# A change to a kernel

A Trainium2 kernel in raw Bass for eight cores. Each change is traced through the code before it is run; then its result is given, and at the end why.

## The inputs

From the reference program:

~~~python
D_MODEL = 1024
BATCH = 16
SEQ = 2048
DEPTH = 1
SB_HEADS = 8
SB_HEAD_DIM = 64
MLA_HEADS = 8
MLA_NOPE_DIM = 64
MLA_ROPE_DIM = 32
MLA_V_DIM = 64
Q_LORA_RANK = 384
KV_LORA_RANK = 256
D_FF = 2816
CONV_WIDTH = 3
BLOCK_Q = 128
ROPE_BASE = 10000.0
EPS = 1e-6
SB_WIDTH = SB_HEADS * SB_HEAD_DIM
MLA_WIDTH = MLA_HEADS * MLA_V_DIM
MIX_WIDTH = SB_WIDTH + MLA_WIDTH
IN_COLS = 3 * SB_WIDTH + Q_LORA_RANK + KV_LORA_RANK + MLA_ROPE_DIM
MLA_QK_DIM = MLA_NOPE_DIM + MLA_ROPE_DIM
def setup_inputs(seed: int = 0) -> dict:
    key = jax.random.key(seed)
    ks = jax.random.split(key, 20)
    f32 = jnp.float32
    def nrm(k, shape, fan_in):
        return jax.random.normal(k, shape, f32) * (fan_in ** -0.5)
    def gain(k, shape):
        return 1.0 + 0.02 * jax.random.normal(k, shape, f32)
    x = jax.random.normal(ks[0], (BATCH, SEQ, D_MODEL), f32)
    offset = jax.random.randint(ks[1], (BATCH, 1), 0, 1024, dtype=jnp.int32)
    positions = (jnp.arange(SEQ, dtype=jnp.int32)[None, :] + offset).astype(jnp.int32)
    return {
        "x": x,
        "positions": positions,
        "g_mix": gain(ks[2], (DEPTH, D_MODEL)),
        "w_in": nrm(ks[3], (DEPTH, D_MODEL, IN_COLS), D_MODEL),
        "g_cq": gain(ks[4], (DEPTH, Q_LORA_RANK)),
        "w_uq": nrm(ks[5], (DEPTH, Q_LORA_RANK, MLA_HEADS * MLA_QK_DIM), Q_LORA_RANK),
        "g_ckv": gain(ks[6], (DEPTH, KV_LORA_RANK)),
        "w_ukv": nrm(ks[7], (DEPTH, KV_LORA_RANK, MLA_HEADS * (MLA_NOPE_DIM + MLA_V_DIM)), KV_LORA_RANK),
        "g_sb_out": gain(ks[8], (DEPTH, SB_WIDTH)),
        "g_mla_out": gain(ks[9], (DEPTH, MLA_WIDTH)),
        "w_out": nrm(ks[10], (DEPTH, MIX_WIDTH, D_MODEL), MIX_WIDTH),
        "g_ffn": gain(ks[11], (DEPTH, D_MODEL)),
        "w_up": nrm(ks[12], (DEPTH, D_MODEL, 2 * D_FF), D_MODEL),
        "conv_w": nrm(ks[13], (DEPTH, CONV_WIDTH, 2 * D_FF), CONV_WIDTH),
        "conv_b": 0.01 * jax.random.normal(ks[14], (DEPTH, 2 * D_FF), f32),
        "w_down": nrm(ks[15], (DEPTH, D_FF, D_MODEL), D_FF),
        "g_final": gain(ks[16], (D_MODEL,)),
    }
~~~

## The kernel

This version passes the check below. Parts that the changes do not touch are left out, as marked.

~~~python
import contextlib
import math
import numpy as np
import ml_dtypes
import concourse.bass as bass
import concourse.mybir as mybir
from concourse.bass_utils import run_bass_kernel_spmd
F32 = mybir.dt.float32
BF16 = mybir.dt.bfloat16
I32 = mybir.dt.int32
U8 = mybir.dt.uint8
AF = mybir.ActivationFunctionType
ALU = mybir.AluOpType
D = 1024
NCORES = 8
EPS = 1e-6
DFF = 2816
NJ = DFF // 128
SB_SCALE = 64 ** -0.5
MLA_SCALE = 96 ** -0.5
TWO_PI = 2.0 * math.pi
CW1 = 6.28125
CW2 = TWO_PI - CW1
PI_SAFE = 3.1415925
WSLOTS = 6
WCOLS = 8 * 256
class Arena:
    def __init__(self, ap, limit):
        self.ap, self.off, self.limit = ap, 0, limit
    def take(self, shape, dt):
        esz = {F32: 4, BF16: 2, I32: 4}[dt]
        free = 1
        for s in shape[1:]:
            free *= s
        nbytes = (free * esz + 31) // 32 * 32
        assert self.off + nbytes <= self.limit, ("arena overflow", self.off, nbytes, self.limit)
        v = self.ap[:, self.off:self.off + free * esz].bitcast(dt)
        self.off += nbytes
        if len(shape) == 3:
            v = v.rearrange("p (a b) -> p a b", a=shape[1])
        elif len(shape) == 4:
            v = v.rearrange("p (a b c) -> p a b c", a=shape[1], b=shape[2])
        return v
class Banks:
    def __init__(self):
        self.taken = [0] * 8
        self.filled = [0] * 8
        self.at = {}
    def use(self, key, bank, takers=1):
        self.filled[bank] += 1
        before = self.taken[bank]
        self.taken[bank] += takers
        self.at[key] = (bank, before, self.filled[bank], self.taken[bank])
class Tally:
    def __init__(self):
        self.n, self.at = 0, {}
    def add(self, key):
        self.n += 1
        self.at[key] = self.n
def build_program(S, NSEQ):
    NB = S // 128
    NT = S // 512
    NU = NSEQ * NT
    assert S % 512 == 0
    nc = bass.Bass("TRN2", target_bir_lowering=False, dynamic_dma_scratch_size=2048)
    def din(name, shape, dt):
        return nc.dram_tensor(name, list(shape), dt, kind="ExternalInput").ap()
    def scratch(name, shape):
        return nc.dram_tensor(name, list(shape), BF16).ap()
# ... lines 70 to 87 left out
    out_d = nc.dram_tensor("out", [NSEQ, S, D], F32, kind="ExternalOutput").ap()
# ... lines 89 to 91 left out
    WC = {"ca": 8 * 208, "cb": 2048, "in": 2048, "uq": 3 * 384, "ukv": 2 * 1024, "out": 2048, "up": 2048}
    def wcols(group, row):
        if group == "dn":
            return 6 * 256 if row % 3 == 2 else WCOLS
        return WC[group]
# ... lines 97 to 100 left out
    def sb_pieces(T):
        return [(pair, hh, kb, max(0, (kb - 4 * T) * 128))
                for pair in range(4) for kb in range(4 * T + 3, -1, -1) for hh in range(2)]
    def ml_pieces(T):
        return [(h, kb, max(0, (kb - 4 * T) * 128)) for h in range(8) for kb in range(4 * T + 3, -1, -1)]
    SBP = [sb_pieces(T) for T in range(NT)]
    MLP = [ml_pieces(T) for T in range(NT)]
    def lags(t, n, k):
        return [t - lag if 0 <= t - lag < n else None for lag in range(k)]
    COST = {"tr": 480, "c": 2240, "ctr": 300, "qk": 1720, "v": 1760, "mA": 920, "mC": 480, "otr": 480,
            "op": 1760, "htr": 480, "ug": 1720, "uv": 1720, "dn": 2400, "norm": 500, "on": 500, "hn": 500, "en": 500, "mB": 500}
    def y_mp(u):
        st = [] if 0 <= u < NU else [("none", -1, 0)] * 25
        for t in range(8 + 2 if 0 <= u < NU else 0):
            if 0 <= t - 1 < 8:
                st.append(("mB", u, t - 1))
            if 0 <= t - 2 < 8:
                st.append(("mC", u, t - 2))
            if t < 8:
                st.append(("mA", u, t))
        return st + [("mstore", u, 0)]
    def y_up(u):
        st = []
        for j in range(NJ + 1):
            if j < NJ:
                st.append(("ug", u, j))
            if j:
                st.append(("cv", u, j - 1))
            if j < NJ:
                st += [("uv", u, j), ("cg", u, j)]
            if j:
                st.append(("gt", u, j - 1))
        return st
    def y_dense(u):
        n, p, d = u + 1, u - 1, u - 2
        m = u if u else -1
        st = [("xload", n, 0), ("xload", n, 1), ("mA", m, 0), ("qn", n, 0), ("dn", d, 0), ("mB", m, 0), ("mA", m, 1), ("norm", n, 0),
              ("xload", n, 2), ("qn", n, 1), ("dn", d, 1), ("mB", m, 1), ("mC", m, 0), ("mA", m, 2), ("tr", n, 0), ("norm", n, 1),
              ("xload", n, 3), ("qn", n, 2), ("mB", m, 2), ("mC", m, 1), ("mA", m, 3), ("dn", d, 2), ("norm", n, 2), ("mB", m, 3),
              ("mC", m, 2), ("mA", m, 4), ("tr", n, 1), ("qn", n, 3), ("mB", m, 4), ("mC", m, 3), ("mA", m, 5), ("dn", d, 3),
              ("norm", n, 3), ("mB", m, 5), ("mC", m, 4), ("mA", m, 6), ("tr", n, 2), ("mB", m, 6), ("mC", m, 5), ("mA", m, 7),
              ("tr", n, 3), ("mB", m, 7), ("mC", m, 6), ("mC", m, 7), ("mstore", m, 0)]
        st += [("dn", d, 4), ("dn", d, 5), ("dn", d, 6), ("dn", d, 7), ("dn", d, 8), ("c", n, 0), ("dn", d, 9), ("c", n, 1), ("ctr", n, 0),
               ("dn", d, 10), ("c", n, 2), ("ctr", n, 1), ("dn", d, 11), ("c", n, 3), ("ctr", n, 2), ("krope", n, 0), ("qo", p, 0),
               ("on", p, 0), ("ctr", n, 3), ("dn", d, 12), ("dn", d, 13), ("qe", d, 0), ("dn", d, 14), ("en", d, 0), ("qe", d, 1),
               ("otr", p, 0), ("dn", d, 15), ("en", d, 1), ("qe", d, 2), ("qo", p, 1), ("en", d, 2), ("qe", d, 3), ("qk", n, 4),
               ("en", d, 3), ("on", p, 1), ("qo", p, 2)]
        st += [("xl", p, i) for i in range(4)]
        st += [("qk", n, 5), ("otr", p, 1), ("on", p, 2), ("qo", p, 3), ("qk", n, 6), ("otr", p, 2), ("on", p, 3), ("qk", n, 7),
               ("kstore", n, 0), ("op", p, 0), ("otr", p, 3), ("op", p, 1), ("qk", n, 0), ("op", p, 2), ("op", p, 3), ("qk", n, 1),
               ("op", p, 4), ("op", p, 5), ("qk", n, 2), ("qh", p, 0), ("op", p, 6), ("hn", p, 0), ("qh", p, 1), ("qk", n, 3),
               ("op", p, 7), ("htr", p, 0), ("hn", p, 1), ("qh", p, 2), ("v", n, 0), ("htr", p, 1), ("hn", p, 2), ("qh", p, 3), ("v", n, 1),
               ("htr", p, 2), ("hn", p, 3), ("v", n, 2), ("htr", p, 3), ("v", n, 3), ("vstore", n, 0)]
        return [it for it in st if 0 <= it[1] < NU]
    def y_tail():
        p, d = NU - 1, NU - 2
        st = [("dn", d, 0), ("qo", p, 0), ("dn", d, 1), ("qo", p, 1), ("on", p, 0), ("dn", d, 2), ("on", p, 1), ("otr", p, 0), ("dn", d, 3), ("qo", p, 2),
              ("otr", p, 1), ("dn", d, 4), ("on", p, 2), ("qo", p, 3), ("dn", d, 5), ("on", p, 3), ("otr", p, 2), ("dn", d, 6), ("otr", p, 3)]
        st += [("dn", d, i) for i in range(7, 14)]
        st += [("qe", d, 0), ("dn", d, 14), ("en", d, 0), ("xl", p, 0), ("qe", d, 1), ("dn", d, 15), ("en", d, 1), ("xl", p, 1), ("qe", d, 2),
               ("en", d, 2), ("xl", p, 2), ("qe", d, 3), ("en", d, 3), ("xl", p, 3)]
        st += [("op", p, i) for i in range(5)]
        st += [("qh", p, 0), ("op", p, 5), ("hn", p, 0), ("qh", p, 1), ("op", p, 6), ("htr", p, 0), ("hn", p, 1), ("qh", p, 2), ("op", p, 7),
               ("htr", p, 1), ("hn", p, 2), ("qh", p, 3), ("htr", p, 2), ("hn", p, 3), ("htr", p, 3)]
        last = [("dn", p, i) for i in range(13)]
        for i in range(4):
            last += [("qe", p, i), ("en", p, i)] + ([("dn", p, 13 + i)] if i < 3 else [])
        return st + y_up(p) + last
    def y_first():
        mp = y_mp(0)
        st = [("tab", 0, 0)] + [("xload", 0, i) for i in range(4)]
        st += [("qn", 0, 0), ("qn", 0, 1), ("norm", 0, 0), ("tr", 0, 0), ("norm", 0, 1), ("qn", 0, 2), ("tr", 0, 1),
               ("norm", 0, 2), ("qn", 0, 3), ("tr", 0, 2), ("norm", 0, 3), ("c", 0, 0), ("tr", 0, 3), ("c", 0, 1),
               ("ctr", 0, 0), ("c", 0, 2), ("ctr", 0, 1), ("c", 0, 3), ("ctr", 0, 2), ("qk", 0, 4), ("ctr", 0, 3),
               ("qk", 0, 5), ("krope", 0, 0), ("qk", 0, 6), ("qk", 0, 7), ("kstore", 0, 0)]
        st += [("v", 0, i) for i in range(4)] + [("vstore", 0, 0)] + mp[:3]
        for oc in range(4):
            st += [("qk", 0, oc)] + mp[3 + 5 * oc:8 + 5 * oc]
        return st + mp[23:]
    def woven(xs, ys):
        def placed(items, cost):
            total = sum(cost) or 1
            at, out = 0, []
            for it, c in zip(items, cost):
                out.append(((at + c / 2) / total, it))
                at += c
            return out
        px = placed(xs, [it[3] for it in xs])
        py = placed(ys, [COST.get(it[0], 1) for it in ys])
        return [it for _, it in sorted(px + py, key=lambda p: p[0])]
    def x_sb(u):
        p = SBP[u % NT]
        out = []
        for t in range(len(p) + 4):
            f = 512 - p[min(t, len(p) - 1)][3]
            out += [("sa", u, t, f), ("sb", u, t, 3 * f)]
        return out
    def x_ml(u):
        p = MLP[u % NT]
        out = []
        for t in range(len(p) + 2):
            f = 512 - p[min(t, len(p) - 1)][2]
            out += [("ma", u, t, f), ("mb", u, t, f)]
        return out
    ORDER = y_first()
    BEFORE = len(ORDER)
# ... lines 207 to 209 left out
    AFTER = len(ORDER)
    ORDER += y_tail()
    def on_scalar(kind, u, i):
        turn = {"mC": u, "qo": u + 1, "otr": u + 1, "qh": u + 1, "htr": u + 1}.get(kind, u - 1)
        light = turn < 0 or turn >= NU or turn % NT < 2
        return kind in ("c", "qe") or light and (kind in ("qn", "qo", "qh") or i % 2 == 0)
    RSTD = {"norm": "qn", "on": "qo", "hn": "qh", "en": "qe", "c": "c"}
# ... lines 217 to 220 left out
    TRN = {"norm": "tr", "on": "otr", "hn": "htr"}
# ... lines 222 to 227 left out
    def ybank(key, takers=1):
        nonlocal ny
        bank = 5 + ny % 3 if BEFORE <= place < AFTER else ny % 8
        if place < BEFORE:
            early[bank] = key
        bk.use(key, bank, takers)
        ny += 1
    def slab(item, group, row, end):
        slab_no.setdefault(item, []).append(len(slab_end))
        slab_end.append(end)
        slab_src.append((group, row))
    for place, it in enumerate(ORDER):
        kind, u, i = it[0], it[1], it[2]
        b, T = divmod(u, NT)
# ... lines 242 to 311 left out
                slab(it, "in", 4, (u, "v", 3))
                slab(it, "in", 5, (u, "v", 3))
            ybank((u, "v", i))
        elif kind == "mA":
            if i == 0:
                slab(it, "uq", 0, (u, "mq", 6))
                slab(it, "uq", 1, (u, "mq", 7))
                slab(it, "ukv", 0, (u, "mkv", 7))
            ybank((u, "mq", i))
            ybank((u, "mkv", i))
        elif kind == "mB":
            kcp_c.add((u, i))
        elif kind == "mC":
            ybank((u, "mtr", i))
        elif kind == "op":
            if i % 4 == 0:
                slab(it, "out", i // 2, (u, "op", i + 3))
                slab(it, "out", i // 2 + 1, (u, "op", i + 3))
            ybank((u, "op", i))
# ... lines 331 to 343 left out
    at = bk.at
    NW = len(slab_end)
# ... lines 346 to 351 left out
    with contextlib.ExitStack() as es:
        def sbt(name, shape, dt):
            return es.enter_context(nc.sbuf_tensor(name, list(shape), dt))
        def sem(name):
            return es.enter_context(nc.semaphore(name))
        ARENA_BYTES = 221 * 1024 + 512
        arena = Arena(sbt("arena", [128, ARENA_BYTES], U8), ARENA_BYTES)
# ... lines 359 to 364 left out
        cos_t = [arena.take([128, NB, 16], F32) for _ in range(NSEQ)]
        sin_t = [arena.take([128, NB, 16], F32) for _ in range(NSEQ)]
# ... lines 367 to 387 left out
        LKS = [arena.take([128, 512], BF16) for _ in range(4)]
# ... lines 389 to 393 left out
        vmst4 = vmst.rearrange("p h (a d) -> p h a d", a=4)
# ... lines 395 to 398 left out
        x1 = arena.take([128, 4, D], F32)
        hT = arena.take([128, 8, 512], BF16)
        hF = arena.take([128, 8, 512], BF16)
        xn = [arena.take([128, D], BF16) for _ in range(2)]
        cn = [arena.take([128, 640], BF16) for _ in range(2)]
        cT = arena.take([128, 5, 512], BF16)
        qtm = [arena.take([128, 4, 96], BF16) for _ in range(2)]
        ktm = [arena.take([128, 4, 96], BF16) for _ in range(2)]
        qr = arena.take([128, 4, 32], F32)
        rq = [arena.take([128, 4, 16], F32) for _ in range(4)]
        gT_flat = arena.take([128, NJ * 512], BF16)
        gT = gT_flat.rearrange("p (a b) -> p a b", a=NJ)
        cgv = [arena.take([128, 2, 514], F32) for _ in range(2)]
        cg, cv = ([t_[:, half, :] for t_ in cgv] for half in range(2))
        th = [arena.take([128, 512], F32) for _ in range(2)]
        junk = th[1].bitcast(BF16)
        hc = arena.take([128, 2 * NJ, 2], F32)
        rec = [arena.take([128, 4], F32) for _ in range(4)]
        tmp = gT_flat.bitcast(F32)
# ... lines 418 to 423 left out
        banks = [es.enter_context(nc.psum_tensor("pb%d" % i, [128, 512], F32)) for i in range(8)]
# ... lines 425 to 434 left out
        l_v = [sem("l_v%d" % i) for i in range(2)]
        l_xt = [sem("l_xt%d" % i) for i in range(2)]
        l_x1 = [sem("l_x1_%d" % i) for i in range(4)]
        st_k, st_v, st_km, st_vm = sem("st_k"), sem("st_v"), sem("st_km"), sem("st_vm")
        st_y = [sem("st_y%d" % i) for i in range(4)]
        s_act, s_dve = sem("s_act"), sem("s_dve")
        d_ms, d_msv, d_rs, d_krc, d_xn, d_kro = (sem(n) for n in ("d_ms", "d_msv", "d_rs", "d_krc", "d_xn", "d_kro"))
        d_trv, d_trig = sem("d_trv"), sem("d_trig")
        d_sp, d_lkz, d_lks, d_av = (sem(n) for n in ("d_sp", "d_lkz", "d_lks", "d_av"))
        d_qr, d_qtm, d_mcopy, d_kcp = (sem(n) for n in ("d_qr", "d_qtm", "d_mcopy", "d_kcp"))
        d_y = sem("d_y")
        d_lin, d_cg, d_cv, d_th, d_sg, d_gt, d_hc, d_hz = (
            sem(n) for n in ("d_lin", "d_cg", "d_cv", "d_th", "d_sg", "d_gt", "d_hc", "d_hz"))
        a_end = []
        n_av = 0
        for u, what, p in a_list:
            T = u % NT
            if what == "s":
                pair, hh, kb, ql = SBP[T][p]
# ... lines 454 to 460 left out
            else:
                a_end.append((full[at[end][0]], at[end][2]))
        def is_full(eng, key):
            i, _, n, _ = at[key]
            eng.wait_ge(full[i], n)
            return banks[i]
        def is_taken(eng, key):
            i, _, _, n = at[key]
            eng.wait_ge(free[i], n)
        def freed(key):
            return free[at[key][0]]
        def wait_sp(eng, u, p):
            eng.wait_ge(d_sp, sp_c.at[(u, p)])
        def wait_a(eng, u, what, p):
            is_taken(eng, (u, "c" if what == "s" else "mz", p))
        def wait_av(eng, k):
            if k >= 0:
                s, v = a_end[k]
                eng.wait_ge(s, v)
        def x_of(u, i):
            return xt[i % 2] if u else x1[:, i, :]
        def x_landed(eng, u, i):
            if u:
                eng.wait_ge(l_xt[i % 2], 16 * (2 * (u - 1) + i // 2 + 1))
            else:
                eng.wait_ge(l_x1[i], 16)
        def slots_free(done, nw):
            return nw < NW and (nw < WSLOTS or slab_end[nw - WSLOTS] in done)
        def slot_is_free(eng, nw):
            if nw >= WSLOTS:
                is_full(eng, slab_end[nw - WSLOTS])
                old = slab_src[nw - WSLOTS]
                if first[old] == nw - WSLOTS:
                    eng.wait_ge(st_w[nw % WSLOTS], 16 * sum(1 for n in first.values() if n % WSLOTS == nw % WSLOTS and n < nw))
        def slab_landed(eng, n):
            casts = sum(1 for m in first.values() if m % WSLOTS == n % WSLOTS and m <= n)
            if first[slab_src[n]] == n:
                eng.wait_ge(l_c[n % WSLOTS], 16 * casts)
            else:
                eng.wait_ge(l_w[n % WSLOTS], 16 * (n // WSLOTS + 1 - casts))
        def ends_of(it):
            kind, u, i = it[0], it[1], it[2]
            if kind == "c":
                return [(u, "ca", i), (u, "cb", i)]
            if kind == "mA":
                return [(u, "mq", i), (u, "mkv", i)]
            return [(u, kind, i)]
        def wait_conv(eng, u, j, half):
            b, T = divmod(u, NT)
            if T:
                eng.wait_ge((d_cg, d_cv)[half], (b * (NT - 1) + T - 1) * NJ + j + 1)
            else:
                is_taken(eng, (u, ("ug", "uv")[half], j))
        class Own:
            def __init__(self, eng, sem_):
                self.eng, self.sem, self.n = eng, sem_, 0
            def settle(self, ins):
                ins.then_inc(self.sem)
                self.n += 1
                self.eng.wait_ge(self.sem, self.n)
        def tensor_program(pe):
            pe.wait_ge(k_cbf, 16)
            def fill(key):
                i, n, _, _ = at[key]
                if n:
                    pe.wait_ge(free[i], n)
                return banks[i]
            def landed(it):
                for n in slab_no.get(it, []):
                    slab_landed(pe, n)
            def wv(n, rows, cols):
                return wsl[n % WSLOTS][:, 0:rows * cols].rearrange("p (a b) -> p a b", a=rows)
            for it in ORDER:
# ... lines 534 to 667 left out
                elif kind == "mA":
# ... lines 669 to 674 left out
                    for kc in range(3):
                        ins = pe.matmul(pq[:, 0:384], lhsT=cT[:, kc, blk * 128:(blk + 1) * 128], rhs=wq[g][:, kc, :], start=(kc == 0), stop=(kc == 2))
                    ins.then_inc(full[at[(u, "mq", i)][0]])
                    for kc in range(2):
                        ins = pe.matmul(pkv[:, :], lhsT=cT[:, 3 + kc, blk * 128:(blk + 1) * 128], rhs=wkv[:, kc, g * 512:(g + 1) * 512], start=(kc == 0), stop=(kc == 1))
                    ins.then_inc(full[at[(u, "mkv", i)][0]])
                elif kind == "mC":
                    key = (u, "mtr", i)
                    ptr = fill(key)[:].bitcast(BF16)
                    pe.wait_ge(d_qtm, u * 8 + i + 1)
                    pe.wait_ge(d_mcopy, u * 8 + i + 1)
                    pe.wait_ge(d_kcp, kcp_c.at[(u, i)])
                    for hl in range(4):
                        pe.transpose(ptr[0:96, hl * 128:(hl + 1) * 128], qtm[i % 2][:, hl, :], ident)
                    for hl in range(4):
                        ins = pe.transpose(ptr[0:96, (4 + hl) * 128:(5 + hl) * 128], ktm[i % 2][:, hl, :], ident)
                    ins.then_inc(full[at[key][0]])
                elif kind == "op":
                    half, blk = divmod(i, 4)
                    if blk == 0:
# ... lines 695 to 713 left out
                elif kind == "dn":
# ... lines 715 to 720 left out
                    for j in range(NJ):
                        ins = pe.matmul(p[:, 0:256], lhsT=gT[:, j, blk * 128:(blk + 1) * 128], rhs=wd[j // 8][:, j % 8, :], start=(j == 0), stop=(j == NJ - 1))
                    ins.then_inc(full[at[(u, "dn", i)][0]])
        def scalar_program(act):
            own = Own(act, s_act)
            squares = 0
            def square(**k):
                nonlocal squares
                if squares:
                    act.wait_ge(d_ms, squares)
                squares += 1
                return act.activation(func=AF.Square, **k)
            def rstd(k, t, w):
                if on_scalar(*k):
                    act.wait_ge(d_ms, ms_c.at[k])
                else:
                    act.wait_ge(d_msv, msv_c.at[k])
                own.settle(act.activation(out=t[:, w:2 * w], in_=t[:, 0:w], func=AF.Ln, bias=EPS))
                act.activation(out=t[:, 2 * w:3 * w], in_=t[:, w:2 * w], func=AF.Exp, scale=-0.5).then_inc(d_rs)
            def evac(key, dst, src, scale=None):
                is_full(act, key)
                if scale is None:
                    ins = act.activation(out=dst, in_=src, func=AF.Copy)
                else:
                    ins = act.activation(out=dst, in_=src, func=AF.Copy, scale=scale)
                ins.then_inc(freed(key))
            def evac_tr(key, dst, parts):
                p = banks[at[key][0]][:].bitcast(BF16)[:, 0:parts * 128]
                evac(key, dst, p.rearrange("p (a b) -> p a b", a=parts))
            for it in ORDER:
# ... lines 751 to 762 left out
                elif kind == "sb":
# ... lines 764 to 771 left out
                    if s1 is not None:
# ... lines 773 to 775 left out
                        if g >= 3:
                            u3, p3 = sb_list[g - 3]
                            is_full(act, (u3, "c", p3))
                            if (u3, p3) in lks_c.at:
                                act.wait_ge(d_lks, lks_c.at[(u3, p3)])
                        act.activation(out=sp_sb[g % 3][:, 0:n], in_=e_sb[g % 2][:, 0:n], func=AF.Ln, bias=1.0).then_inc(d_sp)
                elif kind == "ma":
                    ps = MLP[T]
                    s1 = lags(i, len(ps), 2)[1]
                    if s1 is not None:
# ... lines 786 to 788 left out
                        wait_av(act, k - 4)
                        act.activation(out=a_sb[k % 4][:, 0:n], in_=p[:, 0:n], func=AF.Exp, scale=MLA_SCALE).then_inc(freed((u, "mz", s1)))
                elif kind == "tab":
                    for which, dst in ((0, sin_t[i]), (1, cos_t[i])):
                        act.wait_ge(d_trv, 2 * i + which + 1)
                        act.activation(out=dst, in_=rt1, func=AF.Sin).then_inc(d_trig)
                elif kind == "qn" and on_scalar(kind, u, i):
                    n = xseq.at[(u, i)] - 1
# ... lines 797 to 811 left out
                elif kind == "c":
                    scs = sc[i % 2]
                    pa = is_full(act, (u, "ca", i))
                    if u:
                        act.wait_ge(d_kro, u)
                    act.activation(out=kr_tm[:, i, :], in_=pa[:, 384:416], func=AF.Copy).then_inc(d_krc)
                    square(out=junk[:, 0:384], in_=pa[:, 0:384], scale=384 ** -0.5, accum_out=scs[:, 0:1])
                    pb_ = is_full(act, (u, "cb", i))
                    act.activation(out=junk[:, 512:768], in_=pb_[:, 0:256], func=AF.Square, scale=256 ** -0.5, accum_out=scs[:, 1:2]).then_inc(d_ms)
                    rstd(("c", u, i), scs, 2)
                elif kind == "ctr" and on_scalar(kind, u, i):
# ... lines 823 to 835 left out
                elif kind == "mB":
                    blk, g = divmod(i, 2)
                    m = u * 8 + i
                    s = i % 2
                    qv = is_full(act, (u, "mq", i))[:, 0:384].rearrange("p (h d) -> p h d", h=4)
                    if m:
                        act.wait_ge(d_qtm, m)
                    act.activation(out=qr, in_=qv[:, :, 64:96], func=AF.Copy).then_inc(d_qr)
                    if i >= 2:
                        is_full(act, (u, "mtr", i - 2))
                    act.activation(out=qtm[s][:, :, 0:64], in_=qv[:, :, 0:64], func=AF.Copy).then_inc(freed((u, "mq", i)))
                    kvv = is_full(act, (u, "mkv", i))[:, :].rearrange("p (h d) -> p h d", h=4)
                    act.activation(out=ktm[s][:, :, 0:64], in_=kvv[:, :, 0:64], func=AF.Copy).then_inc(d_mcopy)
                elif kind == "mC" and on_scalar(kind, u, i):
                    blk, g = divmod(i, 2)
                    key = (u, "mtr", i)
                    is_full(act, key)
                    act.wait_ge(st_v, 16 * (u + 1))
                    act.wait_ge(st_k, 16 * (u + 1))
                    ptr = banks[at[key][0]][:].bitcast(BF16)
                    act.activation(out=Qm[0:96, g * 4:g * 4 + 4, blk * 128:(blk + 1) * 128], in_=ptr[0:96, 0:512].rearrange("p (a b) -> p a b", a=4), func=AF.Copy)
                    act.activation(out=kmst[0:96, g * 4:g * 4 + 4, blk * 128:(blk + 1) * 128], in_=ptr[0:96, 512:1024].rearrange("p (a b) -> p a b", a=4), func=AF.Copy).then_inc(freed(key))
                elif kind == "qo" and on_scalar(kind, u, i):
                    if i == 0:
# ... lines 860 to 866 left out
                    square(out=junk[:, 0:512], in_=o_sb[u % 2][:, i, :], scale=512 ** -0.5, accum_out=sos[:, 0:1])
                    act.activation(out=junk[:, 512:1024], in_=o_ml[:, i, :], func=AF.Square, scale=512 ** -0.5, accum_out=sos[:, 1:2]).then_inc(d_ms)
                elif kind == "otr" and on_scalar(kind, u, i):
                    evac_tr((u, "otr", i), oT[:, :, i * 128:(i + 1) * 128], 8)
# ... lines 871 to 876 left out
                elif kind in ("cg", "cv"):
# ... lines 878 to 884 left out
                    if u * NJ + i >= 2:
                        act.wait_ge(d_gt, u * NJ + i - 1)
                    act.activation(out=dst[:, 0:512], in_=p[:], func=AF.Identity, scale=cw[:, cj, 2:3], bias=cw[:, cj, 3:4]).then_inc(d_lin)
                elif kind == "gt":
                    wait_conv(act, u, i, 0)
# ... lines 890 to 895 left out
                    if u == NU - 1:
                        act.activation(out=th[i % 2], in_=cg[i % 2][:, 0:512], func=AF.Silu).then_inc(d_th)
                    else:
                        act.activation(out=th[i % 2], in_=cg[i % 2][:, 0:512], func=AF.Tanh, scale=0.5).then_inc(d_th)
                elif kind == "qe":
                    c = 64 + ((u * 4 + i) % 4) * 4
# ... lines 902 to 904 left out
        def vector_program(dve):
            own = Own(dve, s_dve)
            def evac(key, dst, src, scale=None):
                is_full(dve, key)
                if scale is None:
                    ins = dve.tensor_copy(dst, src)
                else:
                    ins = dve.tensor_scalar(out=dst, in0=src, scalar1=scale, scalar2=None, op0=ALU.mult)
                ins.then_inc(freed(key))
            def evac_tr(key, dst, parts):
                p = banks[at[key][0]][:].bitcast(BF16)[:, 0:parts * 128]
                evac(key, dst, p.rearrange("p (a b) -> p a b", a=parts))
            def mul(out, a, b_, op=ALU.mult):
                return dve.tensor_tensor(out=out, in0=a, in1=b_, op=op)
            def square(out, src, n, ms):
                return dve.scalar_tensor_tensor(out=out, in0=src, scalar=1.0 / n, in1=src, op0=ALU.mult, op1=ALU.mult, accum_out=ms)
            def xn_free(k):
                if xn_before[k] is not None:
                    is_full(dve, xn_before[k])
                return xn[xn_slot[k]]
            dve.wait_ge(k_gmix, 16)
            for it in ORDER:
# ... lines 927 to 943 left out
                elif kind == "sb":
                    ps = SBP[T]
                    s4 = lags(i, len(ps), 5)[4]
                    if s4 is not None and ps[s4][1] == 1 and ps[s4][2] == 0:
                        pair = ps[s4][0]
                        if u >= 2 and pair == 0:
                            dve.wait_ge(d_xn, xn_c.at[("on", u - 2, 3)])
                        evac((u, "o", pair), o_sb[u % 2][:, :, pair * 128:(pair + 1) * 128], banks[4][:].rearrange("p (a b) -> p a b", a=4))
                elif kind == "mb":
                    ps = MLP[T]
                    s2 = lags(i, len(ps), 3)[2]
                    if s2 is not None and ps[s2][1] == 0:
# ... lines 956 to 958 left out
                        if u >= 1 and h == 0:
                            dve.wait_ge(d_xn, xn_c.at[("on", u - 1, 3)])
                        rs = rec[h % 4]
                        own.settle(dve.reciprocal(rs, ov[:, :, 64]))
                        mul(o_ml[:, :, h * 64:(h + 1) * 64], ov[:, :, 0:64], rs.unsqueeze(2).to_broadcast([128, 4, 64])).then_inc(freed(key))
                elif kind == "tab":
                    if i == 0:
# ... lines 966 to 980 left out
                elif kind == "qn" and not on_scalar(kind, u, i):
                    n = xseq.at[(u, i)] - 1
                    c = (n % 8) * 4
                    x_landed(dve, u, i)
                    square(xn_free(("norm", u, i)), x_of(u, i), D, stat[:, c:c + 1]).then_inc(d_msv)
                elif kind == "norm":
                    n = xseq.at[(u, i)] - 1
                    c = (n % 8) * 4
                    dst = xn_free(it)
                    dve.wait_ge(d_rs, rs_c.at[("qn", u, i)])
                    if on_scalar("qn", u, i):
                        x_landed(dve, u, i)
# ... lines 993 to 995 left out
                elif kind == "c":
# ... lines 997 to 1003 left out
                    for nm, lo, hi, s_ in (("ca", 0, 384, 4), ("cb", 384, 640, 5)):
                        key = (u, nm, i)
                        p = is_full(dve, key)
                        ins = dve.scalar_tensor_tensor(out=cn[i % 2][:, lo:hi], in0=p[:, 0:hi - lo], scalar=scs[:, s_:s_ + 1],
                                                       in1=gcb[:, lo:hi], op0=ALU.mult, op1=ALU.mult)
                        ins.then_inc(freed(key))
                elif kind == "ctr" and not on_scalar(kind, u, i):
                    evac_tr((u, "ctr", i), cT[:, :, i * 128:(i + 1) * 128], 5)
                elif kind == "krope":
                    if T == 0:
                        dve.wait_ge(d_trig, 2 * (b + 1))
                    dve.wait_ge(d_krc, u * 4 + 4)
                    if u:
                        dve.wait_ge(d_kcp, kcp_c.at[(u - 1, 7)])
                    cs, sn = cos_t[b][:, 4 * T:4 * T + 4, :], sin_t[b][:, 4 * T:4 * T + 4, :]
                    x1v, x2v = kr_tm[:, :, 0:16], kr_tm[:, :, 16:32]
                    mul(rq[0], x1v, cs)
                    own.settle(mul(rq[1], x2v, sn))
                    mul(kro[:, :, 0:16], rq[0], rq[1], ALU.subtract)
                    mul(rq[2], x2v, cs)
                    own.settle(mul(rq[3], x1v, sn))
                    mul(kro[:, :, 16:32], rq[2], rq[3], ALU.add).then_inc(d_kro)
                elif kind == "qk":
                    key = (u, "qk", i)
# ... lines 1028 to 1033 left out
                            dve.wait_ge(st_km, 16 * u)
                        evac(key, kst[:, i - 4, :], p[:])
                elif kind == "v" and not on_scalar(kind, u, i):
                    key = (u, "v", i)
                    evac(key, vst[:, :, i * 128:(i + 1) * 128], banks[at[key][0]][:].rearrange("p (a b) -> p a b", a=4))
                elif kind == "mB":
                    blk, g = divmod(i, 2)
                    m = u * 8 + i
                    s = i % 2
                    cosb = cos_t[b][:, 4 * T + blk, :].unsqueeze(1).to_broadcast([128, 4, 16])
                    sinb = sin_t[b][:, 4 * T + blk, :].unsqueeze(1).to_broadcast([128, 4, 16])
                    dve.wait_ge(d_qr, m + 1)
                    if i >= 2:
                        is_full(dve, (u, "mtr", i - 2))
                    mul(rq[0], qr[:, :, 0:16], cosb)
                    own.settle(mul(rq[1], qr[:, :, 16:32], sinb))
                    mul(qtm[s][:, :, 64:80], rq[0], rq[1], ALU.subtract)
                    mul(rq[2], qr[:, :, 16:32], cosb)
                    own.settle(mul(rq[3], qr[:, :, 0:16], sinb))
                    mul(qtm[s][:, :, 80:96], rq[2], rq[3], ALU.add).then_inc(d_qtm)
                    key = (u, "mkv", i)
                    if i == 0:
                        dve.wait_ge(k_vone, 1)
                        if u:
                            dve.wait_ge(st_vm, 16 * u)
                    dve.wait_ge(d_mcopy, m + 1)
                    kvv = banks[at[key][0]][:, :].rearrange("p (h d) -> p h d", h=4)
                    dve.tensor_copy(vmst4[:, g * 4:g * 4 + 4, blk, 0:64], kvv[:, :, 64:128]).then_inc(freed(key))
                elif kind == "mC" and not on_scalar(kind, u, i):
                    blk, g = divmod(i, 2)
                    key = (u, "mtr", i)
                    is_full(dve, key)
                    dve.wait_ge(st_v, 16 * (u + 1))
                    dve.wait_ge(st_k, 16 * (u + 1))
                    ptr = banks[at[key][0]][:].bitcast(BF16)
                    dve.tensor_copy(Qm[0:96, g * 4:g * 4 + 4, blk * 128:(blk + 1) * 128], ptr[0:96, 0:512].rearrange("p (a b) -> p a b", a=4))
                    dve.tensor_copy(kmst[0:96, g * 4:g * 4 + 4, blk * 128:(blk + 1) * 128], ptr[0:96, 512:1024].rearrange("p (a b) -> p a b", a=4)).then_inc(freed(key))
                elif kind == "qo" and not on_scalar(kind, u, i):
                    if i == 0:
# ... lines 1073 to 1079 left out
                elif kind == "on":
# ... lines 1081 to 1083 left out
                    dst = xn_free(it)
                    dve.wait_ge(d_rs, rs_c.at[("qo", u, i)])
                    for half, src in ((0, o_sb[u % 2]), (1, o_ml)):
                        ins = dve.scalar_tensor_tensor(out=dst[:, half * 512:(half + 1) * 512], in0=src[:, i, :], scalar=sos[:, 4 + half:5 + half],
# ... lines 1088 to 1091 left out
                elif kind == "op":
                    half, blk = divmod(i, 4)
                    key = (u, "op", i)
                    if half == 0:
                        dve.wait_ge(l_x1[blk], 16 * (u + 1))
                    p = is_full(dve, key)
                    xs = x1[:, blk, half * 512:(half + 1) * 512]
                    mul(xs, p[:], xs, ALU.add).then_inc(freed(key))
                elif kind == "qh" and not on_scalar(kind, u, i):
                    c = 32 + ((u * 4 + i) % 4) * 4
                    is_taken(dve, (u, "op", 4 + i))
                    square(xn_free(("hn", u, i)), x1[:, i, :], D, stat[:, c:c + 1]).then_inc(d_msv)
                elif kind == "hn":
                    n = u * 4 + i
# ... lines 1106 to 1108 left out
                    dst = xn_free(it)
                    dve.wait_ge(d_rs, rs_c.at[("qh", u, i)])
                    dve.scalar_tensor_tensor(out=dst, in0=x1[:, i, :], scalar=stat[:, c + 2:c + 3], in1=gffn, op0=ALU.mult, op1=ALU.mult).then_inc(d_xn)
                elif kind == "htr" and not on_scalar(kind, u, i):
                    evac_tr((u, "htr", i), hF[:, :, i * 128:(i + 1) * 128], 8)
                elif kind in ("cg", "cv"):
# ... lines 1115 to 1124 left out
                    ins = dve.scalar_tensor_tensor(out=dst[:, 2:514], in0=p[:], scalar=w0, in1=dst[:, 2:514], op0=ALU.mult, op1=ALU.add)
                    ins.then_inc(freed(key))
                    if T:
                        is_taken(dve, key)
# ... lines 1129 to 1151 left out
            def weights():
                nonlocal nw
                while slots_free(done, nw):
                    group, row = slab_src[nw]
                    if first[(group, row)] == nw:
                        slot_is_free(pool, nw)
                        pool.dma_start(out=wsl[nw % WSLOTS][:, 0:wcols(group, row)], in_=W32[group][row * 128:(row + 1) * 128, 0:wcols(group, row)]).then_inc(l_c[nw % WSLOTS], 16)
                    nw += 1
# ... lines 1160 to 1206 left out
        def sync_program(sp):
            known, done = set(), set()
            nw = 0
            def weights():
                nonlocal nw
                while slots_free(done, nw):
                    group, row = slab_src[nw]
                    if first[(group, row)] != nw:
                        if group not in known:
                            for slot, n in last_store[group].items():
                                sp.wait_ge(st_w[slot], 16 * n)
                            known.add(group)
                        slot_is_free(sp, nw)
                        sp.dma_start(out=wsl[nw % WSLOTS][:, 0:wcols(group, row)], in_=W16[group][row * 128:(row + 1) * 128, 0:wcols(group, row)]).then_inc(l_w[nw % WSLOTS], 16)
                    nw += 1
            def keep(it):
                for n in slab_no.get(it, []):
                    group, row = slab_src[n]
                    if first[(group, row)] == n:
                        slab_landed(sp, n)
                        sp.dma_start(out=W16[group][row * 128:(row + 1) * 128, 0:wcols(group, row)], in_=wsl[n % WSLOTS][:, 0:wcols(group, row)]).then_inc(st_w[n % WSLOTS], 16)
            def load_kv(u, what, i):
# ... lines 1229 to 1232 left out
                L = 512 * (T + 1)
# ... lines 1234 to 1245 left out
            def kv_after(u, what, i):
                seq = [("s", k) for k in range(4)] + [("m", k) for k in range(8)]
                n = u * 12 + seq.index((what, i)) + 2
                if n < NU * 12:
                    u2, k = divmod(n, 12)
                    load_kv(u2, *seq[k])
# ... lines 1252 to 1331 left out
    def slabs(w, cols):
        k, n = w.shape
        return np.ascontiguousarray(w.reshape(k // 128, 128, n // cols, cols).transpose(2, 1, 0, 3).reshape(n // cols * 128, k // 128 * cols))
# ... lines 1335 to 1350 left out
    def bc(v):
        return np.ascontiguousarray(np.broadcast_to(np.asarray(v, f32)[None, :], (128, v.shape[0])))
# ... lines 1353 to 1381 left out
_PROG_CACHE = {}
def kernel(**inputs):
    x = np.asarray(inputs["x"], np.float32)
    pos = np.asarray(inputs["positions"], np.int32)
    B, S, _ = x.shape
# ... lines 1387 to 1389 left out
    key = (S, nseq)
    if key not in _PROG_CACHE:
        _PROG_CACHE[key] = build_program(S, nseq)
    nc = _PROG_CACHE[key]
    NB = S // 128
# ... lines 1395 to 1405 left out
~~~

## The check

Each version is built for the chip and then run in the instruction-level simulator with its race detector on. The run must end, and the outputs must be finite and agree with the reference within bounds. A version can fail by a data race, a semaphore race, a deadlock, NaN or inf, wrong values, a read of memory that it has not written, or a refusal by the build. The simulator fills memory that was never written with NaN and refuses most reads of bytes that still belong to an earlier tile.

## Change 1, to the kernel above

~~~diff
--- before.py
+++ after.py
@@ -133,23 +133,22 @@
         return st
     def y_dense(u):
         n, p, d = u + 1, u - 1, u - 2
-        m = u if u else -1
-        st = [("xload", n, 0), ("xload", n, 1), ("mA", m, 0), ("qn", n, 0), ("dn", d, 0), ("mB", m, 0), ("mA", m, 1), ("norm", n, 0),
-              ("xload", n, 2), ("qn", n, 1), ("dn", d, 1), ("mB", m, 1), ("mC", m, 0), ("mA", m, 2), ("tr", n, 0), ("norm", n, 1),
-              ("xload", n, 3), ("qn", n, 2), ("mB", m, 2), ("mC", m, 1), ("mA", m, 3), ("dn", d, 2), ("norm", n, 2), ("mB", m, 3),
-              ("mC", m, 2), ("mA", m, 4), ("tr", n, 1), ("qn", n, 3), ("mB", m, 4), ("mC", m, 3), ("mA", m, 5), ("dn", d, 3),
-              ("norm", n, 3), ("mB", m, 5), ("mC", m, 4), ("mA", m, 6), ("tr", n, 2), ("mB", m, 6), ("mC", m, 5), ("mA", m, 7),
-              ("tr", n, 3), ("mB", m, 7), ("mC", m, 6), ("mC", m, 7), ("mstore", m, 0)]
-        st += [("dn", d, 4), ("dn", d, 5), ("dn", d, 6), ("dn", d, 7), ("dn", d, 8), ("c", n, 0), ("dn", d, 9), ("c", n, 1), ("ctr", n, 0),
-               ("dn", d, 10), ("c", n, 2), ("ctr", n, 1), ("dn", d, 11), ("c", n, 3), ("ctr", n, 2), ("krope", n, 0), ("qo", p, 0),
-               ("on", p, 0), ("ctr", n, 3), ("dn", d, 12), ("dn", d, 13), ("qe", d, 0), ("dn", d, 14), ("en", d, 0), ("qe", d, 1),
-               ("otr", p, 0), ("dn", d, 15), ("en", d, 1), ("qe", d, 2), ("qo", p, 1), ("en", d, 2), ("qe", d, 3), ("qk", n, 4),
-               ("en", d, 3), ("on", p, 1), ("qo", p, 2)]
+        mp = y_mp(u if u else -1)
+        st = [("xload", n, 0), ("xload", n, 1)] + mp[:3] + [("dn", d, 0)] + mp[3:9] + [("dn", d, 1)] + mp[9:15]
+        st += [("dn", d, 2)] + mp[15:] + [("dn", d, 3)]
+        st += [("qn", n, 0), ("dn", d, 4), ("qn", n, 1), ("norm", n, 0), ("xload", n, 2), ("dn", d, 5), ("tr", n, 0),
+               ("norm", n, 1), ("xload", n, 3), ("dn", d, 6), ("qn", n, 2), ("tr", n, 1), ("dn", d, 7), ("qn", n, 3),
+               ("norm", n, 2), ("dn", d, 8), ("tr", n, 2), ("dn", d, 9), ("norm", n, 3), ("dn", d, 10),
+               ("tr", n, 3), ("dn", d, 11), ("dn", d, 12), ("dn", d, 13), ("qe", d, 0), ("c", n, 0), ("dn", d, 14),
+               ("en", d, 0), ("qe", d, 1), ("c", n, 1), ("ctr", n, 0), ("dn", d, 15), ("en", d, 1), ("qe", d, 2),
+               ("c", n, 2), ("ctr", n, 1), ("en", d, 2), ("qe", d, 3), ("c", n, 3), ("ctr", n, 2), ("en", d, 3)]
         st += [("xl", p, i) for i in range(4)]
-        st += [("qk", n, 5), ("otr", p, 1), ("on", p, 2), ("qo", p, 3), ("qk", n, 6), ("otr", p, 2), ("on", p, 3), ("qk", n, 7),
-               ("kstore", n, 0), ("op", p, 0), ("otr", p, 3), ("op", p, 1), ("qk", n, 0), ("op", p, 2), ("op", p, 3), ("qk", n, 1),
-               ("op", p, 4), ("op", p, 5), ("qk", n, 2), ("qh", p, 0), ("op", p, 6), ("hn", p, 0), ("qh", p, 1), ("qk", n, 3),
-               ("op", p, 7), ("htr", p, 0), ("hn", p, 1), ("qh", p, 2), ("v", n, 0), ("htr", p, 1), ("hn", p, 2), ("qh", p, 3), ("v", n, 1),
+        st += [("qo", p, 0), ("qk", n, 4), ("ctr", n, 3), ("on", p, 0), ("qo", p, 1), ("qk", n, 5), ("otr", p, 0),
+               ("krope", n, 0), ("on", p, 1), ("qo", p, 2), ("qk", n, 6), ("otr", p, 1), ("qk", n, 7), ("kstore", n, 0),
+               ("on", p, 2), ("qo", p, 3), ("op", p, 0), ("otr", p, 2), ("qk", n, 0), ("on", p, 3), ("op", p, 1),
+               ("otr", p, 3), ("qk", n, 1), ("op", p, 2), ("op", p, 3), ("op", p, 4), ("qk", n, 2), ("op", p, 5),
+               ("qh", p, 0), ("qk", n, 3), ("op", p, 6), ("hn", p, 0), ("qh", p, 1), ("op", p, 7), ("htr", p, 0),
+               ("hn", p, 1), ("qh", p, 2), ("v", n, 0), ("htr", p, 1), ("hn", p, 2), ("qh", p, 3), ("v", n, 1),
                ("htr", p, 2), ("hn", p, 3), ("v", n, 2), ("htr", p, 3), ("v", n, 3), ("vstore", n, 0)]
         return [it for it in st if 0 <= it[1] < NU]
     def y_tail():
@@ -318,7 +317,7 @@
                 slab(it, "uq", 1, (u, "mq", 7))
                 slab(it, "ukv", 0, (u, "mkv", 7))
             ybank((u, "mq", i))
-            ybank((u, "mkv", i))
+            ybank((u, "mkv", i), 2)
         elif kind == "mB":
             kcp_c.add((u, i))
         elif kind == "mC":
@@ -405,7 +404,10 @@
         qtm = [arena.take([128, 4, 96], BF16) for _ in range(2)]
         ktm = [arena.take([128, 4, 96], BF16) for _ in range(2)]
         qr = arena.take([128, 4, 32], F32)
-        rq = [arena.take([128, 4, 16], F32) for _ in range(4)]
+        rp = [arena.take([128, 4, 32], F32) for _ in range(2)]
+        rq = [rp[k // 2][:, :, k % 2 * 16:k % 2 * 16 + 16] for k in range(4)]
+        rp4 = [t_.rearrange("p h (t d) -> p h t d", t=2) for t_ in rp]
+        qr4 = qr.rearrange("p h (t d) -> p h t d", t=2)
         gT_flat = arena.take([128, NJ * 512], BF16)
         gT = gT_flat.rearrange("p (a b) -> p a b", a=NJ)
         cgv = [arena.take([128, 2, 514], F32) for _ in range(2)]
@@ -441,7 +443,7 @@
         d_ms, d_msv, d_rs, d_krc, d_xn, d_kro = (sem(n) for n in ("d_ms", "d_msv", "d_rs", "d_krc", "d_xn", "d_kro"))
         d_trv, d_trig = sem("d_trv"), sem("d_trig")
         d_sp, d_lkz, d_lks, d_av = (sem(n) for n in ("d_sp", "d_lkz", "d_lks", "d_av"))
-        d_qr, d_qtm, d_mcopy, d_kcp = (sem(n) for n in ("d_qr", "d_qtm", "d_mcopy", "d_kcp"))
+        d_qr, d_qtm, d_kcp = (sem(n) for n in ("d_qr", "d_qtm", "d_kcp"))
         d_y = sem("d_y")
         d_lin, d_cg, d_cv, d_th, d_sg, d_gt, d_hc, d_hz = (
             sem(n) for n in ("d_lin", "d_cg", "d_cv", "d_th", "d_sg", "d_gt", "d_hc", "d_hz"))
@@ -682,7 +684,8 @@
                     key = (u, "mtr", i)
                     ptr = fill(key)[:].bitcast(BF16)
                     pe.wait_ge(d_qtm, u * 8 + i + 1)
-                    pe.wait_ge(d_mcopy, u * 8 + i + 1)
+                    is_taken(pe, (u, "mkv", i))
+                    is_taken(pe, (u, "mq", i))
                     pe.wait_ge(d_kcp, kcp_c.at[(u, i)])
                     for hl in range(4):
                         pe.transpose(ptr[0:96, hl * 128:(hl + 1) * 128], qtm[i % 2][:, hl, :], ident)
@@ -845,7 +848,7 @@
                         is_full(act, (u, "mtr", i - 2))
                     act.activation(out=qtm[s][:, :, 0:64], in_=qv[:, :, 0:64], func=AF.Copy).then_inc(freed((u, "mq", i)))
                     kvv = is_full(act, (u, "mkv", i))[:, :].rearrange("p (h d) -> p h d", h=4)
-                    act.activation(out=ktm[s][:, :, 0:64], in_=kvv[:, :, 0:64], func=AF.Copy).then_inc(d_mcopy)
+                    act.activation(out=ktm[s][:, :, 0:64], in_=kvv[:, :, 0:64], func=AF.Copy).then_inc(freed((u, "mkv", i)))
                 elif kind == "mC" and on_scalar(kind, u, i):
                     blk, g = divmod(i, 2)
                     key = (u, "mtr", i)
@@ -1040,25 +1043,22 @@
                     blk, g = divmod(i, 2)
                     m = u * 8 + i
                     s = i % 2
-                    cosb = cos_t[b][:, 4 * T + blk, :].unsqueeze(1).to_broadcast([128, 4, 16])
-                    sinb = sin_t[b][:, 4 * T + blk, :].unsqueeze(1).to_broadcast([128, 4, 16])
-                    dve.wait_ge(d_qr, m + 1)
-                    if i >= 2:
-                        is_full(dve, (u, "mtr", i - 2))
-                    mul(rq[0], qr[:, :, 0:16], cosb)
-                    own.settle(mul(rq[1], qr[:, :, 16:32], sinb))
-                    mul(qtm[s][:, :, 64:80], rq[0], rq[1], ALU.subtract)
-                    mul(rq[2], qr[:, :, 16:32], cosb)
-                    own.settle(mul(rq[3], qr[:, :, 0:16], sinb))
-                    mul(qtm[s][:, :, 80:96], rq[2], rq[3], ALU.add).then_inc(d_qtm)
                     key = (u, "mkv", i)
+                    kvv = is_full(dve, key)[:, :].rearrange("p (h d) -> p h d", h=4)
                     if i == 0:
                         dve.wait_ge(k_vone, 1)
                         if u:
                             dve.wait_ge(st_vm, 16 * u)
-                    dve.wait_ge(d_mcopy, m + 1)
-                    kvv = banks[at[key][0]][:, :].rearrange("p (h d) -> p h d", h=4)
                     dve.tensor_copy(vmst4[:, g * 4:g * 4 + 4, blk, 0:64], kvv[:, :, 64:128]).then_inc(freed(key))
+                    cosb = cos_t[b][:, 4 * T + blk, :].unsqueeze(1).unsqueeze(1).to_broadcast([128, 4, 2, 16])
+                    sinb = sin_t[b][:, 4 * T + blk, :].unsqueeze(1).unsqueeze(1).to_broadcast([128, 4, 2, 16])
+                    dve.wait_ge(d_qr, m + 1)
+                    if i >= 2:
+                        is_full(dve, (u, "mtr", i - 2))
+                    mul(rp4[0], qr4, cosb)
+                    own.settle(mul(rp4[1], qr4, sinb))
+                    mul(qtm[s][:, :, 64:80], rp[0][:, :, 0:16], rp[1][:, :, 16:32], ALU.subtract)
+                    mul(qtm[s][:, :, 80:96], rp[0][:, :, 16:32], rp[1][:, :, 0:16], ALU.add).then_inc(d_qtm)
                 elif kind == "mC" and not on_scalar(kind, u, i):
                     blk, g = divmod(i, 2)
                     key = (u, "mtr", i)
~~~

### Trace

1. The diff, in order.
- `y_dense`: `mp = y_mp(u if u else -1)` replaces the hand-written mA/mB/mC list. The tr, c, qo, on, otr, op and qk items are reordered.
- `ybank((u, "mkv", i), 2)`: each mkv fill now expects two increments of `free[bank]`.
- `rq`: four tiles become column halves of two `rp` tiles. New views are `rp4` and `qr4`.
- `d_mcopy` is deleted.
- Tensor mC: the `d_mcopy` wait becomes `is_taken` on mkv and mq.
- Scalar mB: the `ktm` copy increments `freed((u, "mkv", i))`.
- Vector mB: the `vmst4` copy moves to the front after `is_full`, without the `d_mcopy` wait. The rotation becomes four instructions.

2. Schedule slices. For a live u, `y_mp` gives mA0; mB0, mA1; mB1, mC0, mA2; and so on up to mC7 and mstore. That is 1+2+6·3+2+1 = 24 items plus mstore, 25 in all. The slices `[:3]`, `[3:9]`, `[9:15]`, `[15:]` cover each item once. For u=0, `y_mp(-1)` gives 25 "none" items with u=-1, then mstore -1, and all are dropped by `0 <= it[1] < NU`. Nothing is lost or doubled.

3. Do the moved items break the two `xn` slots? Norm(n,2) and qn(n,2) reuse the slot of norm(n,0), whose reader is tr(n,0). The new list has tr(n,0) before qn(n,2), tr(n,1) before qn(n,3), otr(p,0) before on(p,2) and htr(p,0) before hn(p,2). `xn_free` waits on those transposes, and each stands earlier on the tensor queue. No cycle appears here. Krope(n) waits for `kcp_c.at[(u - 1, 7)]` with its own u, so on mB(·,7) of the previous unit, which precedes it. The xl loads still follow en(d,3). How the x loads and weight slabs are paced lies in `sync_program` and `pool_program`, partly left out.

4. Space and views. Old `rq`: 4·(4·16·4) = 1024 bytes. New `rp`: 2·(4·32·4) = 1024 bytes. `rq[0]` and `rq[1]` are columns 0:16 and 16:32 of `rp[0]`; `rq[2]` and `rq[3]` lie in `rp[1]`. Krope writes and reads the four as before, with its settles intact. `rp4` and `qr4` are [128,4,2,16], and `cosb` broadcasts [128,1,1,16] to that shape. Each has three free dimensions, and the Trainium skill describes the tensor-tensor layout as three 3-D patterns. The shapes agree.

5. Rotation values. `rp[0]` = [x1·cos, x2·cos] and `rp[1]` = [x1·sin, x2·sin]. The first half is `rp[0][0:16] - rp[1][16:32]` = x1·cos − x2·sin. The second is `rp[0][16:32] + rp[1][0:16]` = x2·cos + x1·sin. These equal the old results. Both products precede `own.settle`, so the two reads after it see finished tiles provided the first product ends before the second; the old code used the same one-settle-for-two form. `qr` is overwritten by ScalarE only after `d_qtm >= m`, incremented by the last add.

6. Semaphore counts. Take a mkv fill in a bank whose `taken` stood at 7: `before` = 7 and the target is 9. ScalarE adds one and VectorE adds one. The next fill of that bank waits for 9, so later increments cannot come early, and 9 is met only by both. `is_taken(pe, mkv)` therefore covers the `ktm` copy, and `is_taken(pe, mq)` covers the `qtm` copy. `d_qtm` and `d_kcp` cover the remaining columns. The tensor engine waits for mB items placed earlier in the list, and neither copy waits on mC(i), so no cycle forms. The wait is met by one definite set of increments.

7. Removed waits. `d_mcopy` had two waiters. The tensor one is replaced, per step 6. The vector one, `dve.wait_ge(d_mcopy, m + 1)`, stood just before the `vmst4` copy out of the mkv bank. It made VectorE's read of that bank start after ScalarE's read of it had completed. What replaces it?

8. Trace for (u,i)=(0,0). PE increments `full[bank]` after the mkv matmul. ScalarE, after the `qr` and `qtm` copies, runs `kvv = is_full(act, (u, "mkv", i))` and copies `kvv[:, :, 0:64]`, all 128 partitions. VectorE runs `is_full(dve, key)` on the same count of the same bank and copies `kvv[:, :, 64:128]`, all 128 partitions. The only edge for either is PE's increment. The columns are disjoint but the bank and all four quadrants are shared.

9. Is there any other order between them? VectorE's `d_qr` wait comes after the `vmst4` copy, and `d_qr` precedes ScalarE's `ktm` copy in any case. For i≥2, `is_full(mtr, i-2)` also comes after the copy on VectorE. ScalarE waits for `d_qtm >= m`, which is the previous item. Nothing orders the two reads for i=0, for a middle i=4, or for i=7.

10. Do they meet in time? ScalarE first does a 128-element and a 256-element copy after mq is full, each with a fixed cost of about 200 ns. PE's two mkv matmuls of N=512 take about 430 ns meanwhile. VectorE then starts a 256-element PSUM read of a few hundred ns, and ScalarE's mkv read begins around the middle of it. Overlap is likely, in 8 items per unit.

11. Does read against read count? The Trainium skill's PSUM page states that two engines on one bank and quadrant at once raise `PSUM_COLLISION`, "reads against reads included", disjoint columns too, with wrong data returned. Elsewhere the printed code keeps ScalarE and VectorE apart on a bank by data dependence: c runs ca/cb squares on ScalarE, then `rstd`, then VectorE. Whether the detector flags two reads is the remaining doubt; the listed class names a PSUM bank conflict.

12. Weighing. The schedule, rotation, space and counts close. The unordered pair on the mkv bank remains, met at the first mB. The forecast is a PSUM bank conflict between the ScalarE `ktm` copy and the VectorE `vmst4` copy, with some chance that a read pair goes unreported.

Verdict before the run: it fails with a data race (chance of passing: 30 in 100).

### Result

The version failed with a data race.

~~~text
PsumBankConflict: PSUM bank conflict (core 0): DVE READ(pb1) and the earlier Activation READ(pb1) both use PSUM bank 1, partitions 0-31, and nothing orders them: the earlier instruction is Activation instruction #45 and engine DVE is only synchronized with Activation instructions through #39.
Prior Instruction I-24476 : ACT Activation out=[dt.bfloat16@arena_set+93120:[[113408, 128], [96, 4], [1, 64]]] in=[dt.float32@pb1_set:[[512, 128], [128, 4], [1, 64]], 0, 1, 0] func=ActivationFunctionType.Copy  update:S[free1]++1
Current Instruction I-36254 : DVE TensorCopy out=[dt.bfloat16@arena_set+51616:[[113408, 128], [260, 4], [1, 64]]] in=[dt.float32@pb1_set+64:[[512, 128], [128, 4], [1, 64]]]  update:S[free1]++1
~~~

## Trying a fix

Step 8 found this fault. The prior ACT Activation is the `ktm` copy, the current DVE TensorCopy (`pb1_set+64`) the `vmst4` copy; both update `free1`. Activation instruction #45 lies past #39, the last that DVE is synchronized with.

~~~diff
--- before.py
+++ after.py
@@ -849,4 +849,5 @@
                     act.activation(out=qtm[s][:, :, 0:64], in_=qv[:, :, 0:64], func=AF.Copy).then_inc(freed((u, "mq", i)))
                     kvv = is_full(act, (u, "mkv", i))[:, :].rearrange("p (h d) -> p h d", h=4)
+                    act.wait_ge(freed((u, "mkv", i)), at[(u, "mkv", i)][1] + 1)
                     act.activation(out=ktm[s][:, :, 0:64], in_=kvv[:, :, 0:64], func=AF.Copy).then_inc(freed((u, "mkv", i)))
                 elif kind == "mC" and on_scalar(kind, u, i):
~~~

Only VectorE's `vmst4` increment can supply `before + 1`, since ScalarE's own comes after the wait, so the two reads cannot meet. VectorE copies first and its `d_qr` wait stands later, hence no cycle; at i = 0 ScalarE now also waits behind `st_vm`. Counts stay at two and space is unchanged. What remains is a second fault in the reordered schedule or in left-out lines, which the first fault hid. Chance of passing: 85 in 100.

The patched version failed with a data race.

~~~text
RaceCondition: Single-core race (core 0)
WRITE(arena) without proper synchronization with prior op READ(arena) which is DVE instruction #38, but this WRITE is only synchronized with DVE instructions through #37.
Prior Instruction I-36309 : DVE TensorTensor out=[dt.bfloat16@arena_set+3632:[[113408, 128], [32, 4], [1, 16]]] in=[dt.float32@arena_set+47200:[[56704, 128], [32, 4], [1, 16]], dt.float32@arena_set+47216:[[56704, 128], [32, 4], [1, 16]]] op=AluOpType.add  update:S[d_kro]++1
Current Instruction I-36321 : DVE TensorTensor out=[dt.float32@arena_set+47200:[[56704, 128], [1, 128]]] in=[dt.float32@arena_set+46944:[[56704, 128], [1, 128]], dt.float32@arena_set+1168:[[56704, 128], [0, 4], [0, 2], [1, 16]]] op=AluOpType.mult  update:S[s_dve]++1
~~~

### A second try, on top of the first

The first try cured its fault: the bank conflict is gone and one that it hid shows. The prior instruction, DVE #38 (`update:S[d_kro]++1`), is krope's last add, reading `rq[2]` and `rq[3]` at +47200 and +47216. The current one is `mul(rp4[1], qr4, sinb)` of mB, writing 128 floats from +47200. Krope settles `rq[3]`, #37, but not its add. The old mB wrote `rq[2]` only after settling `rq[1]`, which covered that add; the change's first settle comes with the overwriting product itself. mB needs the add's completion first: `d_kro >= u + 1` at i = 0. Later items are ordered through `d_qtm` and `d_qr`. Krope's own writes follow mB's reads through PE, whose mC waits for `d_qtm` before it fills `ca`, on which ScalarE's `d_krc` rests.

~~~diff
--- before.py
+++ after.py
@@ -1057,4 +1057,6 @@
                     if i >= 2:
                         is_full(dve, (u, "mtr", i - 2))
+                    if i == 0:
+                        dve.wait_ge(d_kro, u + 1)
                     mul(rp4[0], qr4, cosb)
                     own.settle(mul(rp4[1], qr4, sinb))
~~~

Each unit's krope adds one to `d_kro` and stands before that unit's mB items on the same engine, so the wait is always met; the next increment, krope(u + 1), is VectorE's own and follows the wait. Both `rp` tiles are then free before either product. Counts and space stay as they are. The risk left is in later units, where the reordered schedule has not yet been run to the end and some lines are left out. Chance of passing: 80 in 100.

The patched version passed the check.

The runs bear out both faults: the first patch removed the bank conflict, and the check passed once the `d_kro` wait was added. The patched version was not run on a chip. Together they are a cure. The first patch gives up the overlap of the two `mkv` reads. The second adds an order that the race detector asks for; no run shows that a chip would have gone wrong without it, with the `vmst4` copy and mB's first product standing between krope's add and the overwriting product. That krope follows mB through PE's fill of `ca` rests on a left-out tensor line. A wait for `d_kro` at the end of krope would give the same order; that form was not run.

## Why change 1 failed

The rule that decides the first fault is in the message, and the Trainium skill's PSUM page agrees: two engines on one bank and quadrant collide. Before the change, `dve.wait_ge(d_mcopy, m + 1)` kept them apart. The page reports error 1004 and mostly wrong data, so a chip would be harmed whenever the reads overlap; that overlap was not run.

The second fault has its own rule: for the race detector, place in VectorE's queue alone does not order a write after an earlier read of the same bytes. A wait that implies the reader's completion, or an explicit drain, has to stand between them. The old order of products gave that wait through the settle of `rq[1]`.

The trace in hindsight. The forecast was right. A clause of step 11 is false: it says that the listed class names a PSUM bank conflict, but the check as printed lists a data race and never names a bank conflict; the forecast does not rest on it. Steps 7 to 9 decided it. The result settles step 11's open doubt: the detector does flag a pair of reads. Step 10's overlap is an estimate; its numbers (128 and 256 elements, about 430 ns for two matmuls) recount well, but the overlap itself was not run. Step 3's slot reuse rests on `xn_slot`, which is not printed, and step 11's remark that `c` is ordered through `rstd` rests on left-out DVE lines.

The trace missed the second fault, so step 12 is false where it says that the rotation closes. Step 4 checked that krope's settles were intact, and step 5 checked the order inside mB, but neither followed the bytes of `rp[1]` from krope's last add, which no settle follows, to mB's second product. The patched version passed once a wait stood there.

To carry over. When a change drops a semaphore wait between ScalarE and VectorE, check whether both still access one PSUM bank and quadrant: disjoint columns, two reads, or a correct count of takers do not order them. When it also merges writes to a shared scratch tile, check that a completed wait or an explicit drain still stands between the last reader and the new first write, on the same engine too.
